# A change to a kernel

A Trainium2 kernel in Tile. Each change is traced through the code before it is run; then its result is given, and at the end why.

## The inputs

From the reference program:

~~~python
D_MODEL = 1024
BATCH = 1
SEQ = 2048
DEPTH = 2
DEC_BATCH = 8
DEC_SEQ = 4
PAST_LEN = 4096
PAGE_SIZE = 128
N_MIXERS = 2
N_ATTN_LAYERS = (DEPTH + N_MIXERS - 1) // N_MIXERS
N_RWKV_LAYERS = DEPTH // N_MIXERS
N_META = 16
RMS_EPS = 1e-6
A_HEADS = 16
A_KV_HEADS = 4
A_GROUP = A_HEADS // A_KV_HEADS
A_HEAD_DIM = 64
A_WIDTH = A_HEADS * A_HEAD_DIM
A_KV_WIDTH = A_KV_HEADS * A_HEAD_DIM
WINDOW = 128
BLOCK = 128
N_BUCKETS = 32
MAX_DISTANCE = 128
R_HEAD_DIM = 64
R_HEADS = D_MODEL // R_HEAD_DIM
R_WIDTH = R_HEADS * R_HEAD_DIM
DECAY_LORA = 64
ICLR_LORA = 64
GN_EPS = 64e-5
N_SHIFT_MIX = 6
kernel_name = "hybrid_swa_sink_rwkv7_step"
_drawn_inputs = setup_inputs
def setup_inputs(seed: int = 0) -> dict:
    key = jax.random.key(seed)
    ks = jax.random.split(key, 32)
    nrm = jax.random.normal
    f32 = jnp.float32
    NA, NR = N_ATTN_LAYERS, N_RWKV_LAYERS
    return {
        "x_prompt": nrm(ks[0], (BATCH, SEQ, D_MODEL), f32),
        "x_sample": nrm(ks[1], (DEC_BATCH, DEC_SEQ, D_MODEL), f32),
        "cache_win_k": nrm(ks[2], (NA, DEC_BATCH, min(WINDOW, PAST_LEN), A_KV_HEADS, A_HEAD_DIM), f32),
        "cache_win_v": nrm(ks[3], (NA, DEC_BATCH, min(WINDOW, PAST_LEN), A_KV_HEADS, A_HEAD_DIM), f32),
        "state_wkv": 0.3 * nrm(ks[4], (NR, DEC_BATCH, R_HEADS, R_HEAD_DIM, R_HEAD_DIM), f32),
        "state_shift": nrm(ks[5], (NR, DEC_BATCH, D_MODEL), f32),
        "meta_tokens": nrm(ks[6], (N_META, D_MODEL), f32),
        "rel_bias_table": 0.5 * nrm(ks[7], (N_BUCKETS, A_HEADS), f32),
        "norm_gain": 1.0 + 0.05 * nrm(ks[8], (DEPTH, D_MODEL), f32),
        "final_gain": 1.0 + 0.05 * nrm(ks[9], (D_MODEL,), f32),
        "attn_w_in": nrm(ks[10], (NA, D_MODEL, 2 * A_WIDTH + 2 * A_KV_WIDTH), f32) * D_MODEL ** -0.5,
        "attn_sinks": 0.5 * nrm(ks[11], (NA, A_HEADS), f32),
        "attn_w_out": nrm(ks[12], (NA, A_WIDTH, D_MODEL), f32) * A_WIDTH ** -0.5,
        "rwkv_mu": jax.random.uniform(ks[13], (NR, N_SHIFT_MIX, D_MODEL), f32),
        "rwkv_w_in": nrm(ks[14], (NR, 4, D_MODEL, R_WIDTH), f32) * D_MODEL ** -0.5,
        "rwkv_w0": -1.0 + 0.5 * nrm(ks[15], (NR, R_WIDTH), f32),
        "rwkv_w1": nrm(ks[16], (NR, D_MODEL, DECAY_LORA), f32) * D_MODEL ** -0.5,
        "rwkv_w2": 0.5 * nrm(ks[17], (NR, DECAY_LORA, R_WIDTH), f32) * DECAY_LORA ** -0.5,
        "rwkv_a0": 0.5 * nrm(ks[18], (NR, R_WIDTH), f32),
        "rwkv_a1": nrm(ks[19], (NR, D_MODEL, ICLR_LORA), f32) * D_MODEL ** -0.5,
        "rwkv_a2": 0.5 * nrm(ks[20], (NR, ICLR_LORA, R_WIDTH), f32) * ICLR_LORA ** -0.5,
        "rwkv_k_k": 0.85 + 0.05 * nrm(ks[21], (NR, R_WIDTH), f32),
        "rwkv_k_a": 1.0 + 0.05 * nrm(ks[22], (NR, R_WIDTH), f32),
        "rwkv_r_k": 0.1 * nrm(ks[23], (NR, R_HEADS, R_HEAD_DIM), f32),
        "rwkv_ln_gamma": 1.0 + 0.05 * nrm(ks[24], (NR, R_WIDTH), f32),
        "rwkv_ln_beta": 0.02 * nrm(ks[25], (NR, R_WIDTH), f32),
        "rwkv_w_out": nrm(ks[26], (NR, R_WIDTH, D_MODEL), f32) * R_WIDTH ** -0.5,
    }
def setup_inputs(seed=0):
    import zlib
    import numpy as np
    out = dict(_drawn_inputs(seed))
    spreads = {}
    factors = {'attn_sinks': 8.0, 'rwkv_k_k': 4.482, 'rwkv_ln_gamma': 2.707, 'rwkv_ln_beta': 6.633}
    for name, (base, spread) in spreads.items():
        noise = np.random.default_rng([zlib.crc32(name.encode()), seed]).standard_normal(out[name].shape)
        drawn = base * np.exp(spread * noise) if base else spread * noise
        out[name] = __import__('jax').numpy.asarray(drawn.astype(out[name].dtype))
    for name, factor in factors.items():
        out[name] = (out[name] * factor).astype(out[name].dtype)
    return out
~~~

## The kernel

This version passes the check below. Parts that the changes do not touch are left out, as marked.

~~~python
import math
from contextlib import ExitStack
import numpy as np
import concourse.bass as bass
import concourse.tile as tile
from concourse import mybir
from concourse._compat import with_exitstack
F32 = mybir.dt.float32
F16 = mybir.dt.float16
I32 = mybir.dt.int32
AF = mybir.ActivationFunctionType
ALU = mybir.AluOpType
AX = mybir.AxisListType
PSUM = bass.MemoryType.PSUM
DRAM = bass.MemoryType.DRAM
P = 128
D = 1024
KC = 8
NB = 8
# ... lines 20 to 24 left out
def tile_hybrid_step(ctx: ExitStack, tc: tile.TileContext, a, o, c):
    nc = tc.nc
    v_, s_, g_, t_ = nc.vector, nc.scalar, nc.gpsimd, nc.tensor
# ... lines 28 to 31 left out
    def act(out, in_, func=AF.Identity, **kw):
        return s_.activation(out=out, in_=in_, func=func, **kw).ins
    def tt(e, out, in0, in1, op):
        return e.tensor_tensor(out=out, in0=in0, in1=in1, op=op).ins
    def stt(out, in0, scalar, in1, op0, op1):
        v_.scalar_tensor_tensor(out=out, in0=in0, scalar=scalar, in1=in1, op0=op0, op1=op1)
    def dma(out, in_):
        return nc.sync.dma_start(out=out, in_=in_).ins
    cst = ctx.enter_context(tc.tile_pool(name="cst", bufs=1))
    dram = ctx.enter_context(tc.tile_pool(name="dram", bufs=1, space=DRAM))
    dramr = ctx.enter_context(tc.tile_pool(name="dramr", bufs=3, space=DRAM))
    HS = [(0, slice(0, 64)), (1, slice(64, 128))]
# ... lines 44 to 63 left out
    v_d = scratch("v", lambda t: [ntok(t), 2, 512])
# ... lines 65 to 69 left out
    bk_d = per_block("bk", lambda n: [P, KC, n // 32, 64])
    ar_d = per_block("ar", lambda n: [P, n // 32, KC, 64])
# ... lines 72 to 76 left out
    def rms_scale(pool, x, n, junk):
        ssq = pool.tile([P, 1], F32, name="ssq", bufs=2)
        if isinstance(junk, list):
            part = pool.tile([P, 2], F32, name="part", bufs=2)
# ... lines 81 to 144 left out
    def out_rows(kp, ch):
        cols = slice(ch * 512, ch * 512 + 512)
# ... lines 147 to 156 left out
        ch, kp = i // 4, i % 4
# ... lines 158 to 168 left out
    ws_r = wrx.enter_context(tc.tile_pool(name="wsr", bufs=1, side="right", reuse_waits="tile"))
# ... lines 170 to 184 left out
        for ch in range(2):
# ... lines 186 to 190 left out
    with ExitStack() as ph:
        smp = ph.enter_context(tc.tile_pool(name="smp", bufs=1))
        cs = ph.enter_context(tc.tile_pool(name="c0", bufs=1))
        big = ph.enter_context(tc.tile_pool(name="big0", bufs=2))
        wk = ph.enter_context(tc.tile_pool(name="wk0", bufs=1))
# ... lines 196 to 200 left out
        def load_x(b):
            res = []
            for t in blocks[b]:
                if b < 2:
                    room = wk.tile([P, 2, D], F32, name="room", tag=("gT", "qp")[b], bufs=2)
                    res.append((t, load_rows(big, t, room[:, 0]), room[:, 1]))
                else:
                    res.append((t, load_rows(big, t, big.tile([P, D], F32, name="x", tag="xr")), None))
# ... lines 209 to 234 left out
        def keys_values(b, x, prev=None):
# ... lines 236 to 244 left out
            for half in range(2):
# ... lines 246 to 249 left out
                to = slice(112 if b == 0 else P, kp.shape[-1])
# ... lines 251 to 254 left out
            vts = {}
            for t in blocks[b]:
                n, off = ntok(t), place[t][1]
                vt = wk.tile([P, 256], F32, name="vt", tag="vt", bufs=6)
# ... lines 259 to 264 left out
        def queries(b, x):
# ... lines 266 to 268 left out
            for gs in groups(nb):
# ... lines 270 to 272 left out
                sl = slice(gs[0], gs[-1] + 1)
# ... lines 274 to 280 left out
        def gates(b, x):
            nb = width[b]
            gT = wk.tile([P, KC, nb], F32, name="gT", tag="gT", bufs=2)
            for x_, gs in enumerate(groups(nb)):
# ... lines 285 to 287 left out
                sl = slice(gs[0], gs[-1] + 1)
# ... lines 289 to 327 left out
        w_g = [load_block(ws, big, ("big", "xr")[i % 2], pair_cols(1536, i), [KC, P], f"wg{i}", gain0, f"ws{12 + i}", late=i%2) for i in range(8)]
# ... lines 329 to 337 left out
        v_.tensor_scalar(out=sinks, in0=sinks, scalar1=8.0, scalar2=None, op0=ALU.mult)
# ... lines 339 to 347 left out
        def softmax(s, rows, nh, w, sk):
# ... lines 349 to 353 left out
            es = wk.tile([P, 16], F32, name="es", bufs=3)
# ... lines 355 to 501 left out
        for b in range(nblk):
            if b < 2:
                (kf, kp, vts), qp = front[b], qps[b]
            else:
                kf, kp, vts = keys_values(b, xb[b], kp)
# ... lines 507 to 521 left out
            if b + 1 == nblk:
                w_o = [reload(2, i, f"ws{i}") for i in range(8)]
# ... lines 524 to 564 left out
        v_.tensor_copy(out=kt_o.rearrange("p (i c) -> p i c", i=2), in_=ktm[:, 0:2, :])
# ... lines 566 to 570 left out
    wp = wpx.enter_context(tc.tile_pool(name="w1", bufs=1, reuse_waits="tile"))
    wc = wrx.enter_context(tc.tile_pool(name="wc", bufs=1, side="right", reuse_waits="tile"))
# ... lines 573 to 592 left out
    order = [min(1, nblk - 1), 0] + list(range(2, nblk))
# ... lines 594 to 596 left out
    def load_consts():
# ... lines 598 to 606 left out
        v_.tensor_scalar(out=k_k, in0=k_k, scalar1=-1.0, scalar2=None, op0=ALU.mult)
        k_a = vec("k_a", "rwkv_k_a")
        k_b = wp.tile([P, KC, 1], F32, name="k_b")
        v_.tensor_scalar(out=k_b, in0=k_a, scalar1=-0.5, scalar2=1.0, op0=ALU.mult, op1=ALU.add)
        k_h = wp.tile([P, KC, 1], F32, name="k_h")
        v_.tensor_scalar(out=k_h, in0=k_a, scalar1=0.5, scalar2=None, op0=ALU.mult)
        rk = wp.tile([P, KC, 1], F32, name="rk")
        dma(rk[:, :, 0], a["rwkv_r_k"][0].rearrange("(g e) d -> (e d) g", e=2))
        sels = wp.tile([P, 2, KC, 32], F32, name="sels")
# ... lines 616 to 624 left out
        l2t = wp.tile([P, 2, 2, 256], F16, name="l2t")
# ... lines 626 to 629 left out
    with ExitStack() as ph:
        big = ph.enter_context(tc.tile_pool(name="big1", bufs=4, reuse_waits="tile"))
        wk = ph.enter_context(tc.tile_pool(name="wk1", bufs=1, reuse_waits="tile"))
# ... lines 633 to 711 left out
        held = tc.issue_after(st_["load"])
# ... lines 713 to 748 left out
        for b in range(nblk):
# ... lines 750 to 753 left out
            if b == order[0]:
                with tc.issue_after(st_["load"]):
                    w2h, w2l, k_k, k_b, k_h, sel, rsel, fold, rst, rst0, l2s = load_consts()
                prs = [mix_pair(wk, x, xn, st_["dx"], width[b], rk_place(x)) for x in range(2)]
            for _ in range(-(-8 // nblk)):
                if loads:
                    loads.pop(0)()
    idle = lambda: iter(())
    PRE = min(3, len(units) - 1)
    nbuf = {"L": 6, "BK": 4, "Z": 4}
    class Unit:
        pass
    def begin(idx, t, off, n, kind):
        u = Unit()
        u.idx, u.t, u.off, u.n, u.kind = idx, t, off, n, kind
        u.nch = n // 32
        u.np = (u.nch + 1) // 2
        u.cols = slice(off, off + n)
# ... lines 772 to 777 stand in the diff
            room = wl.tile([P, 2, 2 * KC * 64], F32, name="rooml", tag="L", bufs=nbuf["L"])
            u.spare = room[:, 1, 512:768].rearrange("p (g v) -> p g v", v=64)
            u.BKs = room[:, 1, 0:512].rearrange("p (h g c x) -> p h g c x", h=2, g=4, c=1)
        for half in range(2):
            hs = slice(half * 4, half * 4 + 4)
            BK = es.tile([P, 4, 4, 64], F32, name="BK", tag="BK", bufs=nbuf["BK"]) if u.kind == "p" else u.BKs[:, half]
            dma(BK, bk_d[u.blk][:, hs, u.c0:u.c0 + u.nch, :])
            u.BK.append(BK)
        for c2 in range(u.np):
            if u.kind == "p":
                L = wl.tile([P, 2, 2, KC, 64], F32, name="L", tag="L", bufs=nbuf["L"])
            else:
                L = room[:, 0].rearrange("p (e c g x) -> p e c g x", e=2, c=1, g=KC)
            u.L.append(L)
            w, c0 = min(2, u.nch - 2 * c2), u.c0 + 2 * c2
            for e, ps_ in HS:
                dma(L[ps_, e].rearrange("p c g x -> p (c g x)"), ar_d[u.blk][ps_, c0:c0 + w].rearrange("p c g x -> p (c g x)"))
            yield 0.8
    us = [begin(i, *x) for i, x in enumerate(units[:-1])]
    for i, u in enumerate(us):
        u.next = us[i + 1] if i + 1 < len(us) else None
    sample = begin(len(us), *units[-1])
# ... lines 800 to 804 left out
    v_.tensor_copy(out=smk_a, in_=smk_s[:, 0:32])
# ... lines 806 to 810 left out
    def scores(u, c2):
        nch = u.nch
        mk = smk_s if u.kind == "s" else smk
        w = min(2, nch - 2 * c2)
        L = u.L[c2]
        pss = banks(u)
        for g in range(KC):
            for cc in range(w):
                for e, ps_ in HS:
                    u.scored = mm(pss[e][64 * cc:64 * cc + 64, g, :], u.BK[g // 4][ps_, g % 4, 2 * c2 + cc, :], L[ps_, e, cc, g, :], True, True)
        for cc in range(w):
            r0 = 64 * cc
            for e in range(2):
                la = u.LAs[32 * (1 - e):32 * (1 - e) + 32, :, 2 * c2 + cc]
                sc = pss[e][r0:r0 + 32, :, 0:32].rearrange("p (h g) i -> p h g i", h=2)
                if u.kind == "s":
                    for half in range(2):
                        tt(v_, la[:, half], sc[:, half], smk_a[r0:r0 + 32, None, :].broadcast_to([32, 4, 32]), ALU.mult)
                else:
                    act(la, sc)
        for cc in range(w):
            r0 = 64 * cc
            for e in range(2):
                tt(v_, L[OS[e], e, cc], pss[e][r0:r0 + 64], mk[r0:r0 + 64, None, :].broadcast_to([64, KC, 64]), ALU.mult)
    def inverse(u, room=None, ln=None):
        nch = u.nch
        nl = nch * 16
        la_d = dramr.tile([2, nl // 2, 32, 32], F32, name="la_d", tag=f"la_d{nch}")
        u.tt_d = tt_d = dramr.tile([32, 4, 4 * nch * 32], F32, name="tt_d", tag=f"tt_d{nch}")
# ... lines 840 to 842 left out
        eng = v_ if u.idx == 1 else g_
        if u.kind == "m":
            room = wl.tile([P, 2, 32 * 32], F32, name="roomm", tag="L", bufs=nbuf["L"])
        if room is not None:
            LA = room[:, 0].rearrange("p (j i) -> p j i", i=32)
            XX = room[:, 1].rearrange("p (a k i) -> p a k i", a=2, i=32)
        else:
            LA = wk.tile([P, 32, 32], F32, name="LA", tag="LA", bufs=2)
            XX = None
        if XX is None:
            X = wk.tile([P, 16, 32], F32, name="X", tag="X", bufs=2)
            XT = wk.tile([P, 16, 32], F32, name="XT", tag="XT")
        else:
            X, XT = XX[:, 0], XX[:, 1]
        if ln is None:
            ln = wp.tile([P, 32], F32, name="ln", tag=("mu", "rst0")[u.idx % 2])
        if nch < 4:
            g_.memset(LA, 0.0)
            g_.memset(ln, 1.0)
        for hh in range(2):
            dma(LA[hh * 64:hh * 64 + nl], la_d.rearrange("e l j i -> (e l) j i"))
            dma(ln[hh * 64:hh * 64 + nl], ln_d[u.idx].rearrange("q c g i -> (q c g) i"))
        tt(eng, LA, LA, ln.unsqueeze(2).broadcast_to([P, 32, 32]), ALU.mult)
        dma(X, c["laneid"])
        low = 16 if u.kind == "m" else 0
# ... lines 868 to 873 stand in the diff
                shape = [P, ks.stop - ks.start, w]
                if shape[1] <= 0:
                    continue
                tt(eng, XT[:, ks, :w], LA[:, j:j + 1, j + 1:j + 1 + w].broadcast_to(shape), X[:, ks, j:j + 1].broadcast_to(shape), ALU.mult)
                tt(eng, X[:, ks, j + 1:j + 1 + w], X[:, ks, j + 1:j + 1 + w], XT[:, ks, :w], ALU.add)
        for eng, k0, k1 in reversed(cut):
            u.inverted = tt(eng, X[:, k0:k1], X[:, k0:k1], ln[:, None, :].broadcast_to([P, k1 - k0, 32]), ALU.mult)
        for hh in range(2):
            dma(tt_d[hh:32:2].rearrange("k q (l i) -> (q l) k i", i=32), X[hh * 64:hh * 64 + nl])
    def fill(gen, budget):
        while budget > 0:
            x = next(gen, None)
            if x is None:
# ... lines 887 to 890 left out
    with ExitStack() as ph:
        wk = ph.enter_context(tc.tile_pool(name="wk2", bufs=1, reuse_waits="tile"))
# ... lines 893 to 921 left out
        def scaled(b, i0, ps, span, pes, sq, rkh):
            us, off, n, kind = span
            nch, c0 = n // 32, off // 32
            gs, cols = slice(i0, i0 + 2), slice(off, off + n)
# ... lines 926 to 1016 left out
        for x, b in enumerate(order):
# ... lines 1018 to 1028 left out
            for i0 in range(0, 8, 2):
# ... lines 1030 to 1044 left out
                sq = wk.tile([P, 2, nb], F32, name="sq", tag="sq", bufs=1)
# ... lines 1046 to 1048 left out
                sums = [(i0, sq, rkh)]
                if b == order[0]:
                    for i in range(i0, i0 + 2):
                        cols = slice((i // 4) * 512, (i // 4) * 512 + 512)
                        w_vv.append(load_block(wv, ws, f"ws{2 + i % 2}", [(whole, rw[2][:, 2 * (i % 4):2 * (i % 4) + 2, cols])],
# ... lines 1054 to 1056 left out
            if follow is None:
                if delay:
                    todo.append((b, prv))
# ... lines 1060 to 1062 left out
                es = wrx.enter_context(tc.tile_pool(name="es", bufs=1, side="right", reuse_waits="tile"))
                wl = wrx.enter_context(tc.tile_pool(name="wl", bufs=1, side="right", reuse_waits="tile"))
                for u in us[:PRE]:
                    for _ in load_vectors(u):
                        pass
                if nblk > 2:
                    banks = lambda u: [pd.tile([P, KC, 64], F32, name="pz", tag="pd") for _ in range(2)]
                    las = wk.tile([P, 2048], F32, name="las", tag="dx", bufs=1)
                    room1 = wk.tile([P, 2, 1024], F32, name="room1", tag="xn", bufs=1)
                    for i, x0, room in ((1, 0, room1), (0, 1024, None)):
                        u = us[i]
# ... lines 1074 to 1080 stand in the diff
            if not (delay and follow is None):
                todo.append((b, prv))
            if not (delay and follow in (None, order[-1])):
                for tb, pv in todo:
                    for t in blocks[tb]:
                        for _ in values(t, pv):
                            pass
# ... lines 1088 to 1092 left out
                head_sums(hp, *y)
            norms(b, hp)
    with ExitStack() as ph:
        lt = ph.enter_context(tc.tile_pool(name="lt", bufs=1, reuse_waits="tile"))
        zs = ph.enter_context(tc.tile_pool(name="zs", bufs=1, reuse_waits="tile"))
        wk = ph.enter_context(tc.tile_pool(name="wk3", bufs=1, reuse_waits="tile"))
        cs = ph.enter_context(tc.tile_pool(name="c3", bufs=1, reuse_waits="tile"))
# ... lines 1100 to 1106 stand in the diff
            places = ((pr, "Y0"), (pr, "Y1")) if u.idx < PRE and early[0] % 2 else ((pz, "pz"), (pz, "pz"))
            return [place_.tile([P, KC, 64], F32, name="pz", tag=tag) for place_, tag in places]
        w_g, w_o = [], []
        def load_w(m, dst, key, part):
            for i in range(2 * part, 2 * part + 2):
                w = (ws_l if m == 0 else wv).tile([P, 2, 2, 512], F16, name=f"{key}{i}", tag=f"ws{(i + 4) % 8}" if m == 0 else f"wvv{i}")
                dma(w, wsp_d[m][i])
                dst.append(w)
        def late_consts():
            for dst, key in ((lng, "rwkv_ln_gamma"), (lnb, "rwkv_ln_beta")):
                gv = a[key].rearrange("o (g e d) -> o e g d", e=2, d=64)
                for e in range(2):
                    dma(dst[:, e], gv[:, e].broadcast_to([P, 8, 64]))
            dma(fg, a["final_gain"].rearrange("(o d) -> o d", o=1).broadcast_to([P, D]))
        LSs = []
        for i in range(4):
            st = wp.tile([P, 2, KC, 64], F32, name=f"LS_{i}", tag=f"xq{i}")
            for e, es_ in HS:
                act(st[es_, e], ident[es_, None, es_].broadcast_to([64, KC, 64]))
            LSs.append(st)
        Zs = [(zs if i > 1 else wp).tile([P, 2, KC, 64], F32, name=f"Z_{i}", tag=("w2h", "w2l", "Z_2", "Z_3")[i]) for i in range(nbuf["Z"])]
        for e in range(2):
            for i in range(nbuf["Z"]):
                g_.memset(Zs[i][OS[e].start:OS[e].start + 32, e], 0.0)
        lng = lt.tile([P, 2, 8, 64], F32, name="lng")
        lnb = lt.tile([P, 2, 8, 64], F32, name="lnb")
# ... lines 1133 to 1141 stand in the diff
                u.pe = room[:, 128:192].rearrange("p (g c) -> p g c", c=8)
            else:
                u.pe = wk.tile([P, KC, u.nch], F32, name="pe", tag="pe", bufs=4)
            dma(u.pe, pe_d[u.idx])
# ... lines 1146 to 1162 stand in the diff
        MARK = -1
        def new_Z(u, ch):
            Z = Zs[Zcount[0] % nbuf["Z"]]
            Zcount[0] += 1
            for e in range(2):
                load_v(u, ch, e, Z)
            return Z
        def load_v(u, ch, e, Z):
            b0, r0 = OS[e].start, u.off + ch * 32
            anchors["SP"] = dma(Z[b0 + 32:b0 + 64, e].rearrange("p g d -> p (g d)"), v_d[u.t][r0:r0 + 32, e, :])
        LScount = [0]
        over = []
        def keys(u, c2):
            w = min(2, u.nch - 2 * c2)
            if u.kind == "s":
                u.LS[c2] = [u.room[:, 1]]
            else:
                u.LS[c2] = [LSs[(LScount[0] + cc) % 4] for cc in range(w)]
                LScount[0] += 2
            for half in range(2):
                hs = slice(half * 4, half * 4 + 4)
                ps = pz.tile([P, 4, 2, 64], F32, name="kt", tag="pz")
                for j in range(4):
                    t_.transpose(out=ps[:w * 64, j].rearrange("p e d -> p (e d)"),
                                 in_=u.BK[half][:, j, 2 * c2:2 * c2 + w, :].rearrange("p c x -> p (c x)"), identity=ident)
                for cc in range(w):
                    for e in range(2):
                        act(u.LS[c2][cc][OS[e], e, hs, :], ps[cc * 64:cc * 64 + 64, :, e, :])
# ... lines 1191 to 1199 left out
        def released():
            st = ExitStack()
            for x in anchors.values():
                st.enter_context(tc.issue_after(x))
            return st
        def run(gen, budget=None, to=None):
            with released():
                while budget is None or budget > 0:
                    x = next(gen, None)
                    if x is None or (x == MARK and to == MARK):
                        return
                    if budget is not None and x != MARK:
                        budget -= x
        def chain(u, ch):
            Z, L, LS = u.Z[ch], u.L[ch // 2][:, :, ch % 2], u.LS[ch // 2][ch % 2]
            C = [pr.tile([P, 2, 4, 64], F32, name="C", tag=f"C{gh}", bufs=1) for gh in range(2)]
            R0s = wp.tile([P, 4, 64], F32, name="R0s", tag="l1_1")
            head = ExitStack()
            for i in range(4):
                for gh in (1, 0):
                    for e in (1, 0):
                        gr, q0 = gh * 4 + i, quad(e, gh)
                        m = mm(C[0][q0:q0 + 32, 0, i, :], L[:, e, gr, 0:32], Z[:, e, gr, :], True, True)
                        if (i, gh, e) == (0, 1, 1):
                            head.enter_context(tc.issue_after(m))
            head.close()
            anchors["PE"] = m
            anchors["ACT"] = act(R0s, C[0][:, 0])
            if ch + 1 < u.nch:
                Zn = new_Z(u, ch + 1)
                u.Z.append(Zn)
            elif u.next is not None:
                Zn = new_Z(u.next, 0)
                u.next.Z.append(Zn)
            else:
                Zn = None
            yield
            anchors["PE"], anchors["ACT"] = solve(u, ch, Z, R0s, C[1][:, 0])
            yield
            for gh in range(2):
                Sp = C[gh][:, 1]
                gs = slice(4 * gh, 4 * gh + 4)
                for gr in range(4 * gh, 4 * gh + 4):
                    for e, ps_ in HS:
                        anchors["PE"] = mm(Sp[ps_, gr % 4, :], LS[:, e, gr, :], Z[:, e, gr, :], True, True)
                if Zn is None:
                    if gh == 0:
                        u.S = wl.tile([P, KC, 64], F32, name="S", tag="L", bufs=nbuf["L"])
                    tt(v_, u.S[:, gs], Sp, u.pe[:, gs, ch:ch + 1].broadcast_to([P, 4, 64]), ALU.mult)
                else:
                    for e, ps_ in HS:
                        anchors["DVE"] = tt(v_, Zn[ps_, e, gs], Sp[ps_], u.pe[ps_, gs, ch:ch + 1].broadcast_to([64, 4, 64]), ALU.mult)
        def outputs(u, ch):
            if ch % 2 == 0:
                return
            if ch == 1:
                u.Y = []
            x = ch // 2
            Y = pr.tile([P, KC, 64], F32, name=f"Y{x}", tag=f"Y{x}", bufs=1)
            u.Y.append(Y)
            head = ExitStack()
            for gr in range(KC):
                for c_ in (ch, ch - 1):
                    for e in range(2):
                        q0 = 64 * e + 32 * (c_ % 2)
                        m = mm(Y[q0:q0 + 32, gr, :], u.L[x][:, e, c_ % 2, gr, 32:64], u.Z[c_][:, e, gr, :], True, True)
                        if (gr, c_, e) == (0, ch, 0):
                            head.enter_context(tc.issue_after(m))
            head.close()
        def sample_chain(u):
            sw = a["state_wkv"][0].rearrange("(bp b2) (g e) v k -> b2 v g bp e k", b2=2, e=2)
            so = o["new_wkv_s"][0].rearrange("(bp b2) (g e) v k -> b2 v g bp e k", b2=2, e=2)
            Z, L = u.Z[0], u.L[0][:, :, 0]
            ysum = wk.tile([32, 2, KC, 64], F32, name="ysum", tag="LAs", bufs=1)
            R0s = u.spare
            room = [es.tile([P, 2, NB * 64], F32, name=f"room{i}", tag="BK", bufs=nbuf["BK"]) for i in range(2)]
# ... lines 1276 to 1278 left out
            def old_state(gr, ps):
                sl = sls[gr % 2]
# ... lines 1281 to 1307 left out
            LS = u.LS[0][0]
            room = [wk.tile([P, 2, NB * 64], F32, name="room", tag="LA", bufs=2) for _ in range(2)]
# ... lines 1310 to 1329 left out
        def new_state(u, old_state, ums, outs, so, Z, LS):
# ... lines 1331 to 1336 left out
            for gr in range(KC):
                ST = old_state(gr, bank())
                um = ums[gr % 2]
                for e in range(2):
                    tt(v_, um[OS[e]], Z[OS[e], e, gr, None, :].broadcast_to([64, NB, 64]),
                       bmk[OS[e]].unsqueeze(2).broadcast_to([64, NB, 64]), ALU.mult)
                Sp = bank().rearrange("p a b -> p (a b)")
                for e, ps_ in HS:
                    mm(Sp[ps_], LS[OS[e], e, gr, :], um[OS[e]].rearrange("p b v -> p (b v)"), True, True)
                tt(v_, ST, ST, Sp.rearrange("p (b v) -> p b v", v=64), ALU.add)
                tt(v_, ST, ST, u.pe[:, gr, :].unsqueeze(2).broadcast_to([P, NB, 64]), ALU.mult)
# ... lines 1348 to 1350 left out
                sl = outs[gr % 2]
                act(sl.rearrange("p b e k -> p (b e k)"), ps.rearrange("p a b -> p (a b)"))
                for b2 in range(2):
                    for e in range(2):
                        g_.dma_start(out=so[b2, :, gr, :, e], in_=sl[b2 * 64:b2 * 64 + 64, :, e])
                if gr % 2 == 1:
# ... lines 1357 to 1402 stand in the diff
            yield from gate_dense(u, ch)
            yield MARK
            yield from gate_mul(u, ch)
        def gate_dense(u, ch, room=None):
            n = u.n
            if ch == 0:
                u.yp, u.gate_room = [], room
                bi, off = place[u.t]
                u.xg = wk.tile([P, KC // 2, 2, 2, n], F16, name="xg", tag="xg", bufs=1)
                dma(u.xg.rearrange("p q h u n -> p (q h u) n"),
                    xg_d[bi].rearrange("p q h u n -> p (q h u) n")[:, :, off + u.off:off + u.off + n])
# ... lines 1414 to 1420 stand in the diff
            n = u.n
            hs = slice(4 * ch, 4 * ch + 4)
            gt = u.gt if u.gate_room is None else u.gate_room[:, ch]
            g4 = gt[:n].rearrange("p (g e d) -> p g e d", e=2, d=64)
            tt(v_, g4, g4, u.ytm[:n, :, hs, :].rearrange("p e g d -> p g e d"), ALU.mult)
            yps = pf.tile([P, 4, n], F32, name="yps", tag="pd")
            for j in range(4):
                t_.transpose(out=yps[:, j, :], in_=gt[:n, j * P:(j + 1) * P], identity=ident[:n, :n])
            if u.kind == "p":
                yp = wk.tile([P, 2, 4, n], F16, name="yp", tag="yp", bufs=2)
            else:
                if ch == 0:
                    u.yps = wp.tile([P, 2, 2, 4, n], F16, name="yps", tag="rst")
                yp = u.yps[:, ch]
            act(yp[:, 0], yps, scale=1.0 / WSC)
            stt(yp[:, 1], yps, 1.0 / WSC, yp[:, 0], ALU.mult, ALU.subtract)
            u.yp.append(yp)
            yield 0.5
        def project_out(u, ch):
            n, t = u.n, u.t
            if ch == 0:
                u.h1 = lt.tile([P, D], F32, name="h1", tag="h1", bufs=1)
                u.ssq = wk.tile([P, 2], F32, name="ssq2", bufs=2)
                dma(u.h1[:n], h1_d[t] if t else h1_d[0][32:64])
            h1 = u.h1
            sl = slice(ch * 512, (ch + 1) * 512)
            ps = pf.tile([P, 512], F32, name="po", tag="pd")
            yield from dense_steps(ps[:n], lambda kc, part: w_o[ch * 4 + kc // 2][:, kc % 2, part, :],
# ... lines 1449 to 1462 stand in the diff
                else:
                    dma(o["y_prompt"][0, (t - 1) * P:t * P, :], h1)
        def sample_all():
            yield from elementwise(sample)
            sample.room = wl.tile([P, 2, 2, KC, 64], F32, name="rooms", tag="L", bufs=nbuf["L"])
            Z = sample.room[:, 0]
# ... lines 1469 to 1471 left out
            sample.Z.append(Z)
            yield from sample_chain(sample)
            yield from group_norm(sample)
        for i in (1, 0, 2)[:PRE]:
            gen2 = elementwise(us[i])
            for _ in range(1) if i == 2 else gen2:
                with tc.issue_after(us[1].inverted) if i == 2 else ExitStack():
                    next(gen2, None)
        anchors["PE"] = us[PRE - 1].scored
        Z0 = new_Z(us[0], 0)
        for e, ps_ in HS:
            g_.memset(Z0[ps_, e], 0.0)
        us[0].Z.append(Z0)
        for part in range(2):
            load_w(0, w_g, "wg", part)
        keys(us[0], 0)
        if len(us) > 1:
            keys(us[1], 0)
        front = sample_all()
        def both():
            yield from front
            yield from sample.update
# ... lines 1494 to 1507 stand in the diff
            if u.next is not None and (u is us[0] or ch == 3):
                keys(u.next, 1)
            if u.next is not None and ch == 2:
                keys(u.next, 0)
            next(ahead, None)
            if last:
                for _ in ahead:
                    pass
        for i, u in enumerate(us):
            pe, ew = [idle()] * 4, [idle()] * 4
# ... lines 1518 to 1528 stand in the diff
                if (i, ch) == (2, 0) or len(us) == 1:
                    late_consts()
                rec = chain(u, ch)
# ... lines 1532 to 1537 stand in the diff
                run(ew[ch], 1.8)
                run(pe[ch], VB.get((i, ch), (1.2, 1.9))[1])
                if i == 0 and PRE > 2:
                    with released(), tc.issue_after(us[1].inverted):
                        for _ in gen2:
                            pass
                next(rec, None)
                if ch == 1:
                    run(ew[ch])
                elif ch == 0:
                    run(ew[ch], 2.0)
                if i < 2:
                    run(pe[ch], VB.get((i, ch), (0, 0, 1.2))[2])
                else:
                    run(pe[ch], to=MARK)
                    rests.append(pe[ch])
                if u.next is None and ch == 3:
                    after_rhs()
                    room = es.tile([P, 2, 512], F32, name="gts", tag="BK", bufs=nbuf["BK"])
                    run(gate_dense(u, 0, room))
                    run(gate_dense(u, 1, room))
                if (i, ch) == (1, 1):
                    run(rest_v)
                for part in PLAN.get((i, ch), ()):
# ... lines 1562 to 1591 left out
        for _ in rest():
# ... lines 1593 to 1625 left out
    same = (jj[:, None] // 4 == t32[None, :] // 4).astype(f)
# ... lines 1627 to 1641 left out
    out["headsel"] = hs
    out["fold"] = (np.arange(P)[:, None] % 32 == np.arange(16)[None, :]).astype(f)
    return out
def _outs(seq):
    return [("y_prompt", (1, seq, D)), ("y_sample", (8, 4, D)), ("new_k_p", (1, 1, 128, 4, 64)),
            ("new_v_p", (1, 1, 128, 4, 64)), ("new_wkv_p", (1, 1, 16, 64, 64)), ("new_shift_p", (1, 1, D)),
            ("new_k_s", (1, 8, 128, 4, 64)), ("new_v_s", (1, 8, 128, 4, 64)), ("new_wkv_s", (1, 8, 16, 64, 64)),
# ... lines 1649 to 1655 stand in the diff
        arrays["in_" + name] = x
        a[name] = nc.dram_tensor("in_" + name, x.shape, mybir.dt.from_np(x.dtype), kind="ExternalInput").ap()
    for name, x in _consts().items():
        x = np.ascontiguousarray(x)
        arrays["c_" + name] = x
        c[name] = nc.dram_tensor("c_" + name, x.shape, mybir.dt.from_np(x.dtype), kind="ExternalInput").ap()
    outs = _outs(inputs["x_prompt"].shape[1])
    for name, shape in outs:
        o[name] = nc.dram_tensor("out_" + name, shape, F32, kind="ExternalOutput").ap()
    with tile.TileContext(nc, schedule_with_timeline_sim=True) as tc:
        tile_hybrid_step(tc, a, o, c)
    return nc, arrays, ["out_" + name for name, _ in outs]
# ... lines 1668 to 1672 left out
~~~

## The check

Each version is built for the chip and then run in the instruction-level simulator with its race detector on. The run must end, and the outputs must be finite and agree with the reference within bounds. A version can fail by a data race, a semaphore race, a deadlock, NaN or inf, wrong values, a read of memory that it has not written, or a refusal by the build. The simulator fills memory that was never written with NaN and refuses most reads of bytes that still belong to an earlier tile. Tile gives a tile its slot at its first write; tiles of one tag take their slots in the order in which the code first writes them, while other ready work may be reordered; a deadlock over slots is found when the kernel is built. The race detector takes semaphore waits and drains, with what follows from them, as order. Queue order serves between TensorE's matmuls and transposes, except in the row-tile case below; on another engine it does not order a compute instruction's write after an earlier compute instruction's read, whatever the distance. It also counts as data races, when nothing orders them, two engines on one PSUM bank and 32-partition quadrant, reads included; two matmuls from different row tiles of one tiling mode into one bank and quadrant; and two Pool instructions in which different Q7 cores both read or both write the same 16 partitions, the cores being counted from each operand's start partition. A wait on an engine's compute instruction covers its earlier compute instructions. Most reads of SBUF or PSUM bytes last written under another tensor's name are refused, padding included.

## Change 1, to the kernel above

~~~diff
--- before.py
+++ after.py
@@ -772,6 +772,18 @@
         u.Z, u.LS, u.L, u.tt_d = [], [None, None], [], None
         u.blk, u.c0 = place[t][0], (place[t][1] + off) // 32
         return u
+    def load_BK(u):
+        u.BK, u.L = [], []
+        for half in range(2):
+            BK = es.tile([P, 4, 4, 64], F32, name="BK", tag="BK", bufs=nbuf["BK"])
+            dma(BK, bk_d[u.blk][:, half * 4:half * 4 + 4, u.c0:u.c0 + u.nch, :])
+            u.BK.append(BK)
+    def load_L(u, c2):
+        L = wl.tile([P, 2, 2, KC, 64], F32, name="L", tag="L", bufs=nbuf["L"])
+        w, c0 = min(2, u.nch - 2 * c2), u.c0 + 2 * c2
+        for e, ps_ in HS:
+            dma(L[ps_, e].rearrange("p c g x -> p (c g x)"), ar_d[u.blk][ps_, c0:c0 + w].rearrange("p c g x -> p (c g x)"))
+        return L
     def load_vectors(u):
         u.BK, u.L = [], []
         if u.kind != "p":
@@ -868,6 +880,8 @@
         part = {2: 16}.get(u.idx, 0)
         cut = [(v_, 0, part), (g_, part, 16)] if 0 < part < 16 else [(v_, 0, 16)] if part else [(eng, 0, 16)]
         for j in range(low, 31):
+            if j in (8, 16, 23):
+                yield
             w = 3 - j % 4 if u.kind == "s" else 31 - j
             for eng, k0, k1 in cut if w else ():
                 ks = slice(max(low // 2, k0), min(j // 2 + 1, k1))
@@ -1074,7 +1088,8 @@
                         u.LAs = las[:64, x0:x0 + 256 * u.nch].rearrange("p (h c g i) -> p h c g i", h=2, g=4, i=32)
                         for c2 in range(u.np):
                             scores(u, c2)
-                        inverse(u, room, las[:, x0 + 1024 - 32:x0 + 1024] if i == 0 else las[:, 1536:1568])
+                        for _ in inverse(u, room, las[:, x0 + 1024 - 32:x0 + 1024] if i == 0 else las[:, 1536:1568]):
+                            pass
             if follow is not None:
                 xn, dx, l1, l2 = inputs(follow)
                 prs = [mix_pair(wk, x, xn, dx, width[follow], rk_place(x)) for x in range(2)]
@@ -1100,7 +1115,6 @@
         pz = ph.enter_context(tc.tile_pool(name="pz", bufs=2, space=PSUM, reuse_waits="tile"))
         pf = ph.enter_context(tc.tile_pool(name="pf", bufs=2, space=PSUM, reuse_waits="tile"))
         pr = ph.enter_context(tc.tile_pool(name="pr", bufs=1, space=PSUM, reuse_waits="tile"))
-        SQ = 2
         early = [0]
         def banks(u):
             early[0] += 1
@@ -1133,9 +1147,7 @@
         fg = zs.tile([P, D], F32, name="fg")
         def quad(e, gh):
             return 32 * (1 - e + 2 * gh)
-        def elementwise(u):
-            load = idle() if u.L else load_vectors(u)
-            next(load, None)
+        def small_loads(u):
             if u.kind == "s":
                 room = wp.tile([P, 192], F32, name="TTs", tag="l1_0")
                 u.TT = room[:, 0:128].rearrange("p (c g i) -> p c g i", c=1, i=32)
@@ -1146,17 +1158,26 @@
             if u.kind != "m":
                 u.bont = wk.tile([P, 16], F32, name="bont", tag="bont", bufs=4)
                 dma(u.bont[:u.n], bo_d[u.idx])
+        def new_LAs(u):
+            u.LAs = wk.tile([64, 2, u.nch, 4, 32], F32, name="LAs", tag="LAs", bufs=1)
+        def load_TT(u):
+            if u.kind != "s":
+                u.TT = wp.tile([P, u.nch, 4, 32], F32, name="TT", tag=("sels", "l2t")[u.idx % 2])
+            for gh in range(2):
+                dma(u.TT[64 * gh:64 * gh + 64].rearrange("p c g i -> p (c g i)"), u.tt_d[:, gh:4:2].rearrange("k q x -> q k x"))
+        def elementwise(u):
+            load = idle() if u.L else load_vectors(u)
+            next(load, None)
+            small_loads(u)
             if u.tt_d is None:
-                u.LAs = wk.tile([64, 2, u.nch, 4, 32], F32, name="LAs", tag="LAs", bufs=1)
+                new_LAs(u)
                 for c2 in range(u.np):
                     scores(u, c2)
                     next(load, None)
                     yield 0.8
-                inverse(u)
-            if u.kind != "s":
-                u.TT = wp.tile([P, u.nch, 4, 32], F32, name="TT", tag=("sels", "l2t")[u.idx % 2])
-            for gh in range(2):
-                dma(u.TT[64 * gh:64 * gh + 64].rearrange("p c g i -> p (c g i)"), u.tt_d[:, gh:4:2].rearrange("k q x -> q k x"))
+                for _ in inverse(u):
+                    pass
+            load_TT(u)
             yield 0.8
         Zcount = [0]
         anchors = {}
@@ -1357,46 +1378,57 @@
                     yield 0.8
         def group_norm(u):
             n = u.n
-            if u.kind == "s":
-                u.ytm = u.Ys
-            else:
-                u.ytm = lt.tile([P, 2, 8, 64], F32, name="ytm", tag="ytm", bufs=1)
-            y = u.ytm[:n].rearrange("p e g d -> p (e g) d")
             mean = wk.tile([P, 16], F32, name="mean", tag="mean", bufs=2)
             var = wk.tile([P, 16], F32, name="var", tag="var", bufs=2)
             bc = lambda x: x[:n].unsqueeze(2).broadcast_to([n, 16, 64])
-            for e in range(2):
-                v_.tensor_reduce(out=mean[:n, e * 8:e * 8 + 8], in_=u.Y[e][:n], axis=AX.X, op=ALU.add)
-                yield 0.6
-            v_.tensor_scalar(out=mean[:n], in0=mean[:n], scalar1=1.0 / 64, scalar2=None, op0=ALU.mult)
-            if u.kind == "s":
+            vts = []
+            if u.kind != "s":
                 for e in range(2):
-                    tt(v_, u.ytm[:n, e], u.Y[e][:n], mean[:n, e * 8:e * 8 + 8].unsqueeze(2).broadcast_to([n, 8, 64]), ALU.subtract)
-            else:
-                for x in range(2):
-                    for e, ps_ in HS:
+                    vt = wk.tile([P, 8, 64], F32, name="vt", tag="vt", bufs=2)
+                    dma(vt.rearrange("p g d -> p (g d)"), v_d[u.t][u.cols, e, :])
+                    vts.append(vt)
+                yield MARK
+            for x in range(2):
+                ms_ = mean[:n, x * 8:x * 8 + 8]
+                v_.tensor_reduce(out=ms_, in_=u.Y[x][:n], axis=AX.X, op=ALU.add)
+                v_.tensor_scalar(out=ms_, in0=ms_, scalar1=1.0 / 64, scalar2=None, op0=ALU.mult)
+                if vts and x == 0:
+                    for e in range(2):
+                        tt(v_, vts[e], vts[e], u.bont[:n, 8 - e * 8:16 - e * 8].unsqueeze(2).broadcast_to([n, 8, 64]), ALU.mult)
+                    yield MARK
+                if x == 0:
+                    u.ytm = u.Ys if u.kind == "s" else lt.tile([P, 2, 8, 64], F32, name="ytm", tag="ytm", bufs=1)
+                    y = u.ytm[:n].rearrange("p e g d -> p (e g) d")
+                for e, ps_ in HS:
+                    if u.kind == "s" and e == 0:
+                        tt(v_, u.ytm[:n, x], u.Y[x][:n], ms_.unsqueeze(2).broadcast_to([n, 8, 64]), ALU.subtract)
+                    elif u.kind != "s":
                         tt(v_, u.ytm[64 * x:64 * x + 64, e], u.Y[x][ps_],
                            mean[ps_, x * 8:x * 8 + 8].unsqueeze(2).broadcast_to([64, 8, 64]), ALU.subtract)
-                    yield 0.9
+                yield 2.3
             for e in range(2):
-                ysq = wk.tile([P, 8, 64], F32, name="ysq", tag="ysq", bufs=SQ)
+                ysq = u.Y[e] if u.kind != "s" else wk.tile([P, 8, 64], F32, name="ysq", tag="vt", bufs=2)
                 act(ysq[:n], u.ytm[:n, e], AF.Square)
                 v_.tensor_reduce(out=var[:n, e * 8:e * 8 + 8], in_=ysq[:n], axis=AX.X, op=ALU.add)
                 yield 0.6
             with tc.high_priority(offset=5000):
                 g_.tensor_scalar(out=var[:n], in0=var[:n], scalar1=1.0 / 64, scalar2=64e-5, op0=ALU.mult, op1=ALU.add)
                 tt(g_, var[:n], var[:n], mhalf[:n], ALU.pow)
+            yield MARK
             tt(v_, y, y, bc(var), ALU.mult)
             yield 1.1
             yf = u.ytm[:n]
             tt(v_, yf, yf, lng[:n], ALU.mult)
-            yield 1.1
+            yield MARK
             tt(v_, yf, yf, lnb[:n], ALU.add)
             yield 1.1
             for e in range(2):
-                vt = wk.tile([P, 8, 64], F32, name="vt", tag="ysq", bufs=SQ)
-                dma(vt[:n].rearrange("p g d -> p (g d)"), v_d[u.t][u.cols, e, :])
-                tt(v_, vt[:n], vt[:n], u.bont[:n, 8 - e * 8:16 - e * 8].unsqueeze(2).broadcast_to([n, 8, 64]), ALU.mult)
+                if vts:
+                    vt = vts[e]
+                else:
+                    vt = wk.tile([P, 8, 64], F32, name="vt", tag="vt", bufs=2)
+                    dma(vt[:n].rearrange("p g d -> p (g d)"), v_d[u.t][u.cols, e, :])
+                    tt(v_, vt[:n], vt[:n], u.bont[:n, 8 - e * 8:16 - e * 8].unsqueeze(2).broadcast_to([n, 8, 64]), ALU.mult)
                 tt(v_, u.ytm[:n, e], u.ytm[:n, e], vt[:n], ALU.add)
                 yield 1.2
         def gate(u, ch):
@@ -1414,7 +1446,7 @@
             ps = pf.tile([P, 512], F32, name="pd", tag="pd")
             yield from dense_steps(ps[:n], lambda kc, part: w_g[ch * 4 + kc // 2][:, kc % 2, part, :],
                                    lambda kc, part: u.xg[:, kc // 2, part, kc % 2, :])
-            u.gt = gt = wk.tile([P, 512], F32, name="gt", tag="ysq", bufs=SQ) if room is None else room[:, ch]
+            u.gt = gt = wk.tile([P, 512], F32, name="gt", tag="gt", bufs=1) if room is None else room[:, ch]
             act(gt[:n], ps[:n], AF.Tanh, scale=0.5 / WSC)
             stt(gt[:n], gt[:n], 1.0, ps[:n], ALU.add, ALU.mult)
         def gate_mul(u, ch):
@@ -1449,14 +1481,14 @@
                                    lambda kc, part: u.yp[kc // 4][:, part, kc % 4, :])
             stt(h1[:n, sl], ps[:n], 0.5 / WSC, h1[:n, sl], ALU.mult, ALU.add)
             yield MARK
-            sq = wk.tile([P, 512], F32, name="sq", tag="ysq", bufs=SQ)
-            act(sq[:n], h1[:n, sl], AF.Square, accum_out=u.ssq[:n, ch:ch + 1])
+            act(ps[:n], h1[:n, sl], AF.Square, accum_out=u.ssq[:n, ch:ch + 1])
             if ch == 1:
                 ms = wk.tile([P, 2], F32, name="ms2", bufs=2)
                 with tc.high_priority(offset=5000):
                     g_.tensor_scalar(out=ms[:n], in0=u.ssq[:n], scalar1=1.0 / D, scalar2=0.5e-6, op0=ALU.mult, op1=ALU.add)
                     tt(g_, ms[:n, 0:1], ms[:n, 0:1], ms[:n, 1:2], ALU.add)
                     tt(g_, ms[:n, 0:1], ms[:n, 0:1], mhalf[:n, 0:1], ALU.pow)
+                yield MARK
                 stt(h1[:n], h1[:n], ms[:n, 0:1], fg[:n], ALU.mult, ALU.mult)
                 if t == 0:
                     dma(o["y_sample"].rearrange("b t d -> (b t) d"), h1[:32])
@@ -1494,14 +1526,94 @@
         background = both()
         room_v[0] = pf
         PLAN = {(1, 2): [2], (1, 3): [3], (2, 0): [4], (2, 1): [5], (2, 2): [6], (2, 3): [7]}
-        side, rests = [], []
+        side, rests, marked = [], [], []
+        tails, seen = {}, []
+        def in_order():
+            traced = nc.cur_bb.bb.instructions
+            if seen:
+                start = next(k for k in reversed(range(len(traced))) if traced[k] is seen[0]) + 1
+                for x in traced[start:]:
+                    if x.engine in (mybir.EngineType.DVE, mybir.EngineType.Activation, mybir.EngineType.Pool):
+                        if x.engine in tails:
+                            tc.add_manual_dep(x, tails[x.engine].name, mybir.DependencyInfo(
+                                mybir.DependencyClass.NoSync, mybir.DependencyReason.DATA), reason="in order")
+                        tails[x.engine] = x
+            seen[:] = [traced[-1]]
+        def steady(i, u, pe):
+            prev, s = us[i - 1], us[i + 2]
+            norm = norms_.pop(prev.idx, None)
+            if norm is None:
+                norm = group_norm(prev)
+                run(norm, to=MARK)
+                run(norm, to=MARK)
+            if i == 2:
+                in_order()
+            for ch in range(4):
+                if (i, ch) == (2, 0):
+                    late_consts()
+                rec = chain(u, ch)
+                next(rec)
+                after_rhs()
+                if ch in (1, 2):
+                    with released():
+                        if ch == 1:
+                            new_LAs(s)
+                        else:
+                            outputs(u, 1)
+                        scores(s, ch - 1)
+                run(pe[ch], 1.2)
+                next(rec)
+                with released():
+                    if ch == 0:
+                        if i > 2:
+                            keys(u, 1)
+                        first = L0s.pop(s.idx, None)
+                        load_BK(s)
+                        s.L.append(first or load_L(s, 0))
+                        small_loads(s)
+                    if ch == 1:
+                        s.L.append(load_L(s, 1))
+                    if ch == 3:
+                        keys(u.next, 0)
+                        if i + 3 < len(us):
+                            L0s[i + 3] = load_L(us[i + 3], 0)
+                        inv[s.idx] = inverse(s)
+                        next(inv[s.idx])
+                    elif us[i + 1].idx in inv:
+                        next(inv[i + 1], None)
+                        if ch == 2:
+                            load_TT(us[i + 1])
+                if ch < 3:
+                    run(norm, to=MARK)
+                else:
+                    norms_[u.idx] = group_norm(u)
+                    run(norms_[u.idx], to=MARK)
+                    run(norms_[u.idx], to=MARK)
+                run(pe[ch], 1.9)
+                next(rec, None)
+                run(pe[ch], to=MARK)
+                rests.append(pe[ch])
+                if ch == 1 and i > 2:
+                    marked.append(pe[ch])
+                for part in PLAN.get((i, ch), ()):
+                    with released():
+                        load_w(*((0, w_g, "wg", part) if part < 4 else (1, w_o, "wo", part - 4)))
+                in_order()
+            side.append(lambda: outputs(u, 3))
+        norms_, L0s, inv = {}, {}, {}
         def after_rhs():
-            for gen in rests:
-                run(gen)
+            for gen in list(rests):
+                rests.remove(gen)
+                if gen in marked:
+                    run(gen, to=MARK)
+                    marked.remove(gen)
+                    rests.append(gen)
+                else:
+                    run(gen)
             with released():
                 for fn in side:
                     fn()
-            del side[:], rests[:]
+            del side[:]
         def side_work(u, ch, ahead, last):
             if u.kind == "p":
                 outputs(u, ch)
@@ -1518,11 +1630,14 @@
             if i > 2:
                 pe[0], pe[1] = project_out(us[i - 2], 0), project_out(us[i - 2], 1)
             if i > 1:
-                norm = group_norm(us[i - 1])
-                ew[0] = ew[1] = norm
                 pe[2], pe[3] = gate(us[i - 1], 0), gate(us[i - 1], 1)
             if i < 2:
                 pe = [rest_v] * 4
+            if 1 < i < len(us) - 2:
+                steady(i, u, pe)
+                continue
+            if i > 1:
+                ew[0] = ew[1] = norms_.pop(i - 1, None) or group_norm(us[i - 1])
             soon = i + 3 if i < 1 else i + 2
             ahead = elementwise(us[soon]) if soon < len(us) and i != 1 else idle()
             for ch in range(u.nch):
@@ -1532,6 +1647,13 @@
                 with released() if i == 0 else ExitStack():
                     next(rec)
                 after_rhs()
+                if i + 1 in inv and i > 1:
+                    with released():
+                        if ch == 0:
+                            keys(u, 1)
+                        next(inv[i + 1], None)
+                        if ch == 2:
+                            load_TT(us[i + 1])
                 run(ew[ch], 1.2)
                 run(pe[ch], VB.get((i, ch), (1.2, 1.9))[0])
                 next(rec)
@@ -1649,7 +1771,7 @@
             ("new_shift_s", (1, 8, D))]
 def build(inputs):
     import concourse.bacc as bacc
-    nc = bacc.Bacc("TRN2", target_bir_lowering=False, num_devices=1, dynamic_dma_scratch_size=4096)
+    nc = bacc.Bacc("TRN2", target_bir_lowering=False, num_devices=1, dynamic_dma_scratch_size=2048)
     arrays, a, c, o = {}, {}, {}, {}
     for name in _INS:
         x = np.ascontiguousarray(inputs[name])
~~~

### Trace

1. Hunks in order.
- `load_BK`, `load_L`: split loads of tags "BK" (4 slots) and "L" (6 slots).
- `inverse` becomes a generator, yielding at j = 8, 16, 23. The printed early caller drains it.
- `SQ` goes. `elementwise` is split into `small_loads`, `new_LAs`, `load_TT`.
- `group_norm`: v loads move first, the statistics loop is per Y tile, squares go into `u.Y[e]`, tag "ysq" becomes "vt", MARKs are added.
- `gt` gets its own tag, `bufs=1`. `project_out` squares into `ps` and gains a MARK.
- `in_order`, `steady`, `after_rhs` with `marked`, and the loop branches.
- Scratch 4096 to 2048.

2. Does every `inverse` caller run it out? `elementwise` has `for _ in inverse(u): pass`. The early place has the same. In `steady`, ch 3 makes `inv[s.idx]` and steps it to j=8. In the next unit that object is `us[i+1]`; ch 0, 1, 2 step it to 16, 23 and the end, and ch 2 calls `load_TT` after the third step, when the `tt_d` DMA is traced. For i=2, us[3] is not in `inv`; it came from `elementwise(us[3])` at i=0. At i=len-2 the non-steady branch makes the same three steps, and its fourth hits the default None. XT has one slot: of the inverses that `steady` makes, the next starts at ch 3, after the former ended at ch 2. `u.inverted` is still set by the drained runs. Closed.

3. LAs, one slot: `new_LAs(s)` at ch 1, first written by `scores(s, 0)`; `scores(s, 1)` at ch 2; the head of `inverse` at ch 3. The copy of LAs to `la_d` is in left-out lines, but the loads from `la_d` precede the j loop, so that copy is due in the first step. `scores(s,0)` needs BK and L[0], both appended at ch 0; `scores(s,1)` needs L[1], appended at ch 1. Indices agree.

4. BK slots. At ch 0 of i=3, `keys(u, 1)` reads u.BK, then `load_BK(s)` takes two. Live: us[4] and us[5], four in all. At i=2, `keys(us[2],1)` comes from the `side_work` of (1,3), which `after_rhs` runs at (2,0), before `load_BK(s)`. For i=len-2, `keys(u,1)` is in the new branch at ch 0; for the last unit `side_work` calls keys at ch 2 and 3. None is missed or done twice. LSs: `keys(u.next,0)` at ch 3 takes the pair held by u.LS[0], while chain ch 3 reads u.LS[1]; `keys(u,1)` at the next ch 0 replaces the previous unit's LS[1], whose chain is done.

5. L slots. At ch 3 of i: u.L[1], two of i+1, two of s, and L0s[i+3] make six; u.L[0] was last read by `outputs(u, 1)` at ch 2. Next ch 1 adds s.L[1] after `outputs(prev,3)` ran from `side` at ch 0: again six. First trip i=2: us[2] two, us[3] two, us[4] two. Last steady i=14, if us has 17 units: s=16, `i+3 < len(us)` false, L0s[16] popped. No slot cycle.

6. Z ring of four fixed tiles, where a wrong order means wrong data. Chain ch 2 creates Z3; `outputs(u,1)` reads Z0, Z1 at ch 2 before chain ch 3 reuses Z0's tile for the next unit. `outputs(u,3)` runs in `after_rhs` of the next ch 0; by then that chain has taken the Z0 and Z1 tiles only. It reads Z2, Z3. Intact. The lambda binds steady's own u, so later units do not alter it.

7. Y tiles and the norm. Marks: m1 after the v loads, m2 after the bonus multiply, m3 before `bc(var)`, m4 after `lng`, then the end. At ch 3 of u the norm runs to m2 and reads only Y[0], written at ch 2. At next ch 0 `after_rhs` writes Y[1], then the norm reaches m3 and so passes the last use of both Ys. The next `outputs(u,1)` takes Y0 at ch 2. Is the square into PSUM destructive? Both subtract passes end before the square loop starts. The output is fp32 on ScalarE, which the Trainium skill's PSUM page permits; the bank use by two engines on one tile is ordered by Tile. Later matmuls into Y have both flags True, so stale contents do not add.

8. Is Y[x] wholly read by x's two halves? `[ps_]` for both e cover 128 partitions, and ytm rows 64x to 64x+63 get both e planes. Mean columns for x are ready. `y` is bound at x=0. For the sample, `e == 0` gives one subtract per x with 32 rows, and its squares go to "vt" tiles. Its Ys/Y definitions are left out; the earlier code also wrote ytm plane 0 before the subtract that read Y[1].

9. "vt", two slots: held by vts until the norm ends at ch 2; the next norm allocates at ch 3. ytm, one slot: the previous reader `gate_mul(prev,1)` runs in `after_rhs` at ch 0, before the norm crosses m2. The full `vt` DMA needs 128 rows; norms are built for indices from 1 up, kind "p".

10. `gt`, one slot: gate 0 at ch 2, its `gate_mul` at the ch 3 `after_rhs`, then gate 1 writes. ytm is final at ch 2, before `gate_mul`. The end room comes after `after_rhs`, so `gate_room` is not changed under an open generator.

11. `project_out` ch 1 for i>2: stopped at the first MARK, put in `marked`; ch 2 `after_rhs` runs to the new MARK and re-appends it; ch 3 finishes it. `list(rests)` makes the removal safe. If budgets ran past a MARK, the later runs only find less work. h1 is free before next ch 0. The `ps` square follows the `stt` reading ps; same tile, tracked.

12. `in_order` chains DVE, ACT and Pool instructions in trace order. Edges point from later to earlier, so they agree with data edges and slot order; no cycle arises. Could a NoSync edge displace a real dependency to the same predecessor? The printed lines show only an added edge. Could `is seen[0]` miss? It holds if the list hands back the same objects, which no printed line settles. These are residual doubts.

13. bont and `pe` have four slots; at ch 0 live are i-1, i, i+1, s: four. TT alternates: us[i+1] reuses the slot of us[i-1], whose solves are over.

14. Space: "ysq" 2 x 2048 becomes "vt" 2 x 2048, plus gt 2048; the scratch frees 2048. Net zero per partition. Does the halved scratch hold the Pool DMAs? A state DMA has 64 x 4 runs, 256 descriptors over 16 engines, 16 each plus one completion descriptor; 2048 bytes at 16 bytes hold about 128. It fits.

15. Steady skips, for its units, those of lines 1562 to 1591 that stand in the loop body. If those ran the sample background at i≥2, its LA or BK rooms could collide with new work; they are left out and nothing printed shows it.

16. Weighing: no fault found on the printed lines. The riskiest new access is the square written into `u.Y[e]`, closed by the x loop ending before it and by `outputs(u, 1)` at ch 2 after m3. Next is the delayed `outputs(u,3)` against the Z ring, closed in step 6. The expectation is a pass, with doubt left for `in_order` and the skipped hidden lines.

Verdict before the run: it passes the check (chance of passing: 74 in 100).

### Result

The version passed the check. It also gave the right result on a Trainium2 chip.

## Why change 1 passed

A near version deadlocked:

~~~text
DeadlockException: Deadlock detected!
Tile BK_20712 (needed by I-20713, InstDMACopy from kernel.py::39) is waiting for a slot of tag 'BK' (without tag= or offset=, a tile's tag is its name) of pool 'es' (bufs=4); all of that tag's slots are held by BK_19464, BK_19466, BK_20100, BK_20102.
Tile ytm_20542 (needed by I-20551, InstTensorTensor from kernel.py::35) is waiting for a slot of tag 'ytm' (without tag= or offset=, a tile's tag is its name) of pool 'lt' (bufs=1); all of that tag's slots are held by ytm_19989.
If the tiles on a line above must be live at the same time, raise bufs= for their tag or give some of them another tag.
  line 1794, in kernel: nc, arrays, outs = build(inputs)
[cut]
~~~

From that version to this one:

~~~diff
--- before.py
+++ after.py
@@ -1379,9 +1379,4 @@
         def group_norm(u):
             n = u.n
-            if u.kind == "s":
-                u.ytm = u.Ys
-            else:
-                u.ytm = lt.tile([P, 2, 8, 64], F32, name="ytm", tag="ytm", bufs=1)
-            y = u.ytm[:n].rearrange("p e g d -> p (e g) d")
             mean = wk.tile([P, 16], F32, name="mean", tag="mean", bufs=2)
             var = wk.tile([P, 16], F32, name="var", tag="var", bufs=2)
@@ -1398,4 +1393,11 @@
                 v_.tensor_reduce(out=ms_, in_=u.Y[x][:n], axis=AX.X, op=ALU.add)
                 v_.tensor_scalar(out=ms_, in0=ms_, scalar1=1.0 / 64, scalar2=None, op0=ALU.mult)
+                if vts and x == 0:
+                    for e in range(2):
+                        tt(v_, vts[e], vts[e], u.bont[:n, 8 - e * 8:16 - e * 8].unsqueeze(2).broadcast_to([n, 8, 64]), ALU.mult)
+                    yield MARK
+                if x == 0:
+                    u.ytm = u.Ys if u.kind == "s" else lt.tile([P, 2, 8, 64], F32, name="ytm", tag="ytm", bufs=1)
+                    y = u.ytm[:n].rearrange("p e g d -> p (e g) d")
                 for e, ps_ in HS:
                     if u.kind == "s" and e == 0:
@@ -1405,8 +1407,4 @@
                            mean[ps_, x * 8:x * 8 + 8].unsqueeze(2).broadcast_to([64, 8, 64]), ALU.subtract)
                 yield 2.3
-                if vts and x == 0:
-                    for e in range(2):
-                        tt(v_, vts[e], vts[e], u.bont[:n, 8 - e * 8:16 - e * 8].unsqueeze(2).broadcast_to([n, 8, 64]), ALU.mult)
-                    yield MARK
             for e in range(2):
                 ysq = u.Y[e] if u.kind != "s" else wk.tile([P, 8, 64], F32, name="ysq", tag="vt", bufs=2)
~~~

The easiest place to break is the single slot `tag="ytm", bufs=1` under the chain that `in_order` lays over each engine's DVE, Activation and Pool instructions. `steady` steps the new norm to two MARKs at ch 3. The previous ytm still has a reader to come: the multiply in `gate_mul` for half 1, traced in `after_rhs` at the next ch 0. Here the second stop, `if vts and x == 0: ... yield MARK`, stands before the `lt.tile` call and the subtract. So the first write of the new ytm is traced at ch 0 after `after_rhs`, behind that reader.

In the near version the MARK came after the x = 0 subtracts. The second run at ch 3 therefore traced a write of the new ytm ahead of the reader. The write needs the slot, the slot needs the reader, and the NoSync edges hold the DVE reader behind the write. The message shows ytm_20542, needed by the InstTensorTensor I-20551, waiting on ytm_19989. I-20551 is likely such a subtract; the message does not name the blocked reader. The BK_20712 wait is likely downstream, since the diff leaves the BK code alone.

The deciding rule is from the code (`in_order`) and the stated Tile rule that a slot is given at first write.

The trace in hindsight. Step 9 decided it: `gate_mul(prev,1)` runs in `after_rhs` "before the norm crosses m2". It did not tie this to the in-order chain.

Step 12 is false in "so they agree with data edges and slot order; no cycle arises": trace order does not guarantee that an old tile's last reader comes before the new tile's first write, and the near version, whose `in_order` is the same, deadlocked. Only the place of m2 prevents it.

Step 13 is false in "at ch 0 live are i-1, i, i+1, s: four": the `pe` of i-1 ends with its chain and its `bont` at m2, both before, so three are live.

The end of step 3's LAs argument and step 15 rested on left-out lines; step 14's scratch capacity on a guess. The pass settles the build doubts on `in_order`, space and the skipped lines; the chip run gave the right result too.

To carry over. When a change chains an engine's instructions in trace order, check for each one-slot tag that the new tile's first write is traced after the old tile's last reader, counting the generator's MARKs at every step.
